# A change to a kernel

A Trainium2 kernel in Tile for eight cores. Each change is traced through the code before it is run; then its result is given, and at the end why.

## The inputs

From the reference program:

~~~python
D_MODEL = 1024
BATCH = 1
SEQ = 1024
DEPTH = 2
N_A_LAYERS = DEPTH // 2
N_B_LAYERS = DEPTH - N_A_LAYERS
MLSTM_HEADS = 8
MLSTM_QK_DIM = D_MODEL // 2 // MLSTM_HEADS
MLSTM_V_DIM = D_MODEL // MLSTM_HEADS
MLSTM_CHUNK = 64
MLSTM_SPLITS = [MLSTM_HEADS * MLSTM_QK_DIM, MLSTM_HEADS * MLSTM_QK_DIM, MLSTM_HEADS * MLSTM_V_DIM,
                MLSTM_HEADS * MLSTM_V_DIM, MLSTM_HEADS, MLSTM_HEADS]
MLSTM_IN = sum(MLSTM_SPLITS)
FOX_HEADS = 16
FOX_HEAD_DIM = D_MODEL // FOX_HEADS
FOX_BLOCK = 128
D_FF = 2816
CONV_WIDTH = 3
EPS = 1e-6
kernel_name = 'hybrid_mlstm_fox_yoco_trunk'
_drawn_inputs = setup_float32
def setup_float32(seed: int = 0) -> dict:
    key = jax.random.key(0)
    ks = jax.random.split(key, 24)
    D, H = D_MODEL, MLSTM_HEADS
    f32 = jnp.float32
    def nrm(k, shape, scale):
        return jax.random.normal(k, shape, f32) * scale
    def gain(k, shape):
        return 1.0 + 0.05 * jax.random.normal(k, shape, f32)
    x = jax.random.normal(ks[0], (BATCH, SEQ, D), f32)
    norm_mix_pre = gain(ks[1], (DEPTH, D))
    norm_mix_post = gain(ks[2], (DEPTH, D))
    norm_ffn_pre = gain(ks[3], (DEPTH, D))
    norm_ffn_post = gain(ks[4], (DEPTH, D))
    mlstm_w_in = nrm(ks[5], (N_A_LAYERS, D, MLSTM_IN), D ** -0.5)
    mlstm_b_gate = jnp.concatenate([
        nrm(ks[6], (N_A_LAYERS, H), 0.1),
        jax.random.uniform(ks[7], (N_A_LAYERS, H), f32, minval=3.0, maxval=6.0)], axis=-1)
    mlstm_norm = gain(ks[8], (N_A_LAYERS, H * MLSTM_V_DIM))
    mlstm_w_out = nrm(ks[9], (N_A_LAYERS, H * MLSTM_V_DIM, D), (H * MLSTM_V_DIM) ** -0.5)
    kv_norm = gain(ks[10], (D,))
    kv_w = nrm(ks[11], (D, 2 * D + FOX_HEADS), D ** -0.5)
    kv_b_f = jax.random.uniform(ks[12], (FOX_HEADS,), f32, minval=1.0, maxval=6.0)
    fox_w_qg = nrm(ks[13], (N_B_LAYERS, D, 2 * D), D ** -0.5)
    fox_w_out = nrm(ks[14], (N_B_LAYERS, D, D), D ** -0.5)
    ffn_w_up = nrm(ks[15], (DEPTH, D, 2 * D_FF), D ** -0.5)
    ffn_conv_w = nrm(ks[16], (DEPTH, CONV_WIDTH, 2 * D_FF), CONV_WIDTH ** -0.5)
    ffn_conv_b = nrm(ks[17], (DEPTH, 2 * D_FF), 0.02)
    ffn_w_down = nrm(ks[18], (DEPTH, D_FF, D), D_FF ** -0.5)
    return {'x': x, 'norm_mix_pre': norm_mix_pre, 'norm_mix_post': norm_mix_post,
            'norm_ffn_pre': norm_ffn_pre, 'norm_ffn_post': norm_ffn_post,
            'mlstm_w_in': mlstm_w_in, 'mlstm_b_gate': mlstm_b_gate, 'mlstm_norm': mlstm_norm,
            'mlstm_w_out': mlstm_w_out, 'kv_norm': kv_norm, 'kv_w': kv_w, 'kv_b_f': kv_b_f,
            'fox_w_qg': fox_w_qg, 'fox_w_out': fox_w_out, 'ffn_w_up': ffn_w_up,
            'ffn_conv_w': ffn_conv_w, 'ffn_conv_b': ffn_conv_b, 'ffn_w_down': ffn_w_down}
def setup_float32(seed=0):
    import zlib
    import numpy as np
    out = dict(_drawn_inputs(seed))
    spreads = {}
    factors = {}
    for name, (base, spread) in spreads.items():
        noise = np.random.default_rng([zlib.crc32(name.encode()), seed]).standard_normal(out[name].shape)
        drawn = base * np.exp(spread * noise) if base else spread * noise
        out[name] = __import__('jax').numpy.asarray(drawn.astype(out[name].dtype))
    for name, factor in factors.items():
        out[name] = (out[name] * factor).astype(out[name].dtype)
    return out
def setup_inputs():
    return {k: jnp.asarray(v).astype(jnp.bfloat16) for k, v in setup_float32(0).items()}
~~~

## The kernel

This version passes the check below. Parts that the changes do not touch are left out, as marked.

~~~python
from contextlib import ExitStack
from concourse import bass, mybir
F32 = mybir.dt.float32
BF = mybir.dt.bfloat16
ACT = mybir.ActivationFunctionType
ALU = mybir.AluOpType
AX = mybir.AxisListType
G8 = [list(range(8))]
EPS = 1e-6
D = 1024
NEG = -1.0e30
SEGS = ((0, 512), (512, 384), (896, 128))
# ... lines 13 to 16 left out
def kernel(tc, ins, outs):
    nc = tc.nc
    pid = nc.partition_id()
    V, A, P, T, Y = nc.vector, nc.scalar, nc.gpsimd, nc.tensor, nc.sync
    sync_dep = mybir.DependencyInfo(mybir.DependencyClass.Sync, mybir.DependencyReason.DATA)
    with ExitStack() as es:
        cst = es.enter_context(tc.sbuf_pool(name="cst", bufs=1))
        wts = es.enter_context(tc.sbuf_pool(name="wts", bufs=1))
        reg = es.enter_context(tc.sbuf_pool(name="reg", bufs=1))
        rg2 = es.enter_context(tc.sbuf_pool(name="rg2", bufs=1))
        act = es.enter_context(tc.sbuf_pool(name="act", bufs=1))
# ... lines 28 to 37 stand in the diff
            return reg.tile(shape, dt, name=name, tag=name, offset=off)
        def r2tile(shape, dt, name, off):
            return rg2.tile(shape, dt, name=name, tag=name, offset=off)
        def after(inst, *deps):
            for d in deps:
                if d is not None:
                    tc.add_manual_dep(inst.ins, d.ins.name, sync_dep, reason="dma_gate")
            return inst
        A.preload_act_table_set("natural_log_exp_and_others")
        x_sb = cst.tile([128, D], BF, name="x_sb")
        Y.dma_start(out=x_sb[:], in_=ins["x"][0])
        nrow = cst.tile([40, 128], BF, name="nrow")
        A.dma_start(out=nrow[0:16, :], in_=ins["norm_mix_pre"].rearrange("l (k p) -> (l k) p", p=128))
# ... lines 51 to 59 left out
        bgb = cst.tile([128, 16], BF, name="bgb")
        Y.dma_start(out=bgb[:], in_=ins["mlstm_b_gate"][0:1, :].partition_broadcast(128))
        mnw = cst.tile([128, 128], BF, name="mnw")
        Y.dma_start(out=mnw[:], in_=ins["mlstm_norm"][0:1, :].partition_broadcast(128))
        ones = cst.tile([128, 128], F32, name="ones")
        V.memset(ones[:], 1.0)
        idf = cst.tile([128, 128], F32, name="idf")
        P.affine_select(idf[:], ones[:], pattern=[[-1, 128]], compare_op=ALU.is_equal, fill=0.0, base=0, channel_multiplier=1)
        idb = cst.tile([128, 128], BF, name="idb")
        V.tensor_copy(idb[:], idf[:])
        mhalf = cst.tile([128, 8], F32, name="mhalf")
        V.memset(mhalf[:], -0.5)
        def rstd(src, name):
            r = sml.tile([128, src.shape[-1]], F32, name=name)
            P.tensor_tensor(r[:], src, mhalf[:, 0 : src.shape[-1]], ALU.pow)
            return r
        def diag(r, name, r2=None):
            d = tmp.tile([128, 128], BF, name=name, tag=name)
            if r2 is None:
                V.tensor_scalar(d[:], idb[:], r, None, ALU.mult)
            else:
                V.tensor_scalar(d[:], idb[:], r, r2, ALU.mult, ALU.mult)
            return d
        def junk():
            return tmp.tile([128, 1024], BF, name="jk", tag="jk", bufs=1)
        def warm(n):
            w = tp_tile([128, 512], F32, "warm")
            for _ in range(n):
                T.matmul(w[:], idb[:], x_sb[:, 0:512], start=True, stop=True)
        def stats(proj, wb, name, xres=None):
            st = sml.tile([128, 3, 4], F32, name="st")
            V.memset(st[:, :, 3:4], 0.0)
            V.memset(st[:, 0, 3:4], EPS)
            yw = act.tile([128, D], BF, name=name + "yw", tag="yw")
            for q, (c, n) in enumerate(SEGS):
                sl = slice(c, c + n)
                y = proj(q)
                ys = tmp.tile([128, 512], BF, name="ys", tag="ys", bufs=1)
                A.copy(ys[:, 0:n], y)
                j = junk()
                A.activation(j[:, 0:n], y, ACT.Square, scale=1.0 / 32, accum_out=st[:, 0, q : q + 1])
                V.tensor_tensor(yw[:, sl], ys[:, 0:n], wb[:, sl], ALU.mult)
# ... lines 102 to 108 stand in the diff
                    V.tensor_tensor_reduce(j[:, 0:n], yw[:, sl], yw[:, sl], 1.0 / D, 0.0, ALU.mult, ALU.add, st[:, 1, q : q + 1])
                V.tensor_tensor_reduce(j[:, 0:n], yw[:, sl], xres[:, sl], 2.0 / D, 0.0, ALU.mult, ALU.add, st[:, 2, q : q + 1])
            sm = sml.tile([128, 3], F32, name="sm")
            k = 3 if xres is not None else 1
            V.tensor_reduce(sm[:, 0:k], st[:, 0:k, :], AX.X, ALU.add)
            return yw, sm
        def turned(xb, dB, yw=None, dA=None):
            hps = [tp_tile([128, 4, 128], F32, "hps") for _ in range(2)]
            for kt in range(8):
                sl = slice(kt * 128, kt * 128 + 128)
                o = hps[kt // 4][:, kt % 4, :]
                T.matmul(o, xb[:, sl], dB[:], start=True, stop=yw is None)
# ... lines 121 to 131 stand in the diff
            s1 = sml.tile([128, 1], F32, name="s1")
            V.scalar_tensor_tensor(s1[:], u[:], r[:], s0, ALU.mult, ALU.add)
            t1 = sml.tile([128, 1], F32, name="t1")
            V.tensor_scalar(t1[:], s1[:], 0.0, EPS, ALU.max, ALU.add)
            r2 = rstd(t1[:], "r2")
            dB = diag(r2[:], "dB")
            dA = diag(r[:], "dA", r2[:])
            return r, yw, s1, turned(xb, dB, yw, dA)
        def update(r, yw, xres, name):
            x1 = xres if name != "a" else act.tile([128, D], F32, name=name + "x", tag="xr")
            x1b = act.tile([128, D], BF, name=name + "xb", tag="xb")
            V.scalar_tensor_tensor(x1[:], yw[:], r[:], xres[:], ALU.mult, ALU.add)
            A.copy(x1b[:], x1[:])
            return x1, x1b
        def gather(hps, wcol):
            halls = [rtile([128, 8, 256], BF, f"hall{p}", p * 4096) for p in range(4)]
            srcs = [r2tile([128, 256], BF, f"hs{p}", 512 * p) for p in range(4)]
            if wcol is None:
                for p in range(2):
                    A.copy(srcs[p][:], hps[0][:, 2 * p : 2 * p + 2, :])
                    V.tensor_copy(srcs[2 + p][:], hps[1][:, 2 * p : 2 * p + 2, :])
            else:
                for p in range(2):
                    for q in range(2):
                        kt = 2 * p + q
                        A.activation(
                            srcs[p][:, q * 128 : q * 128 + 128], hps[0][:, kt, :], ACT.Copy, scale=ncol[:, wcol + kt : wcol + kt + 1]
                        )
                    V.tensor_tensor(
                        srcs[2 + p][:].rearrange("p (k t) -> p k t", k=2),
                        hps[1][:, 2 * p : 2 * p + 2, :],
                        ncol[:, wcol + 4 + 2 * p : wcol + 6 + 2 * p].unsqueeze(2).broadcast_to([128, 2, 128]),
# ... lines 164 to 174 left out
        def hrhs(halls, kt, hf):
            o = (kt % 2) * 128
            return halls[kt // 2][:, 4 * hf : 4 * hf + 4, o : o + 128]
        def hlhs(halls, kt, r):
            o = (kt % 2) * 128
            return halls[kt // 2][:, r, o : o + 128]
# ... lines 181 to 184 left out
        def out_proj(mixA, wo, then=None):
            def seg(q):
                c, n = SEGS[q]
                y = mm_tile("yo")
                for r in range(8):
                    m = T.matmul(y[:, 0:n], mixA[:, r, :], wo[:, r, c : c + n], start=r == 0, stop=r == 7)
                if q == 0 and then:
                    then(m)
                return y[:, 0:n]
            return seg
# ... lines 195 to 223 left out
        PAIRS = {0: ((0, 1), (2, 3)), 1: ((0, 1), (2, 3), (4, 5), (6, 7))}
        def piece(i, hf):
            t0 = max(128 * i, 512 * hf)
# ... lines 227 to 235 left out
        s0 = cst.tile([128, 1], F32, name="s0")
# ... lines 237 to 243 left out
        hps = turned(x_sb, dB)
        H = gather(hps, 0)
# ... lines 246 to 252 left out
        mkrb = cst.tile([128, 128], BF, name="mkrb")
# ... lines 254 to 262 left out
        vps = [mm_tile("vps0"), mm_tile("vps1")]
        qk = mm_tile("qkps")
        first_mm = None
        for kt in range(8):
            for r in range(8):
                c0 = (r % 4) * 256
                m = T.matmul(vps[r // 4][:, c0 : c0 + 130], hlhs(H, kt, r), win[:, kt, 256:386], start=kt == 0 and c0 % 512 == 0, stop=kt == 7 and c0 % 512 > 0)
                first_mm = first_mm or m
            for hf in range(2):
                T.matmul(qk[:, hf * 512 : hf * 512 + 512], win[:, kt, 0:128], hrhs(H, kt, hf), start=kt == 0, stop=kt == 7)
        after(Y.dma_start(out=win[:, :, 128:256], in_=w_in[:, :, bass.ds(pid * 128 + 2048, 128)]), first_mm)
        wo = [wts.tile([128, 8, D], BF, name="wo0", tag="wo")]
# ... lines 275 to 278 left out
        def load_up(l, c, *dep):
            w = wts.tile([128, 8, 512], BF, name=f"wup{l}_{c}", tag=f"wup{c}")
            src = ins["ffn_w_up"][l].rearrange("(k p) c -> p k c", p=128)
            for gv in range(2):
                c0 = gv * 2816 + c * 256
                after(Y.dma_start(out=w[:, :, gv * 256 : gv * 256 + 256], in_=src[:, :, c0 : c0 + 256]), *dep)
            return w
        def load_down(l, c, *dep):
            w = rtile([128, 2, D], BF, f"wdn{l}_{c}", c * 4096)
            src = ins["ffn_w_down"][l].rearrange("(f p) d -> p f d", p=128)
            after(Y.dma_start(out=w[:], in_=src[:, 2 * c : 2 * c + 2, :]), *dep)
            return w
        wpost = []
        def load_wpost(nm, l, *dep):
            t = cst.tile([128, D], BF, name=f"{nm}{l}", tag="wpost", bufs=2)
            after(Y.dma_start(out=t[:], in_=ins[nm][l : l + 1, :].partition_broadcast(128)), *dep)
            wpost.append(t)
# ... lines 296 to 302 stand in the diff
        bfx = cst.tile([128, 2], BF, name="bfx")
        Y.dma_start(out=bfx[:], in_=ins["kv_b_f"].rearrange("(o c) -> o c", o=1)[:, bass.ds(pid * 2, 2)].partition_broadcast(128))
        load_wpost("norm_ffn_post", 0)
        wup[0] += [load_up(0, 1)]
        wkq = wts.tile([128, 8, 514], BF, name="wkq", tag="wqk")
        kvw = ins["kv_w"].rearrange("(k p) c -> p k c", p=128)
        qgw = ins["fox_w_qg"][0].rearrange("(k p) c -> p k c", p=128)
        Y.dma_start(out=wkq[:, :, 0:128], in_=kvw[:, :, bass.ds(pid * 128, 128)])
        Y.dma_start(out=wkq[:, :, 128:256], in_=kvw[:, :, bass.ds(pid * 128 + 1024, 128)])
        Y.dma_start(out=wkq[:, :, 256:258], in_=kvw[:, :, bass.ds(pid * 2 + 2048, 2)])
        Y.dma_start(out=wkq[:, :, 258:386], in_=qgw[:, :, bass.ds(pid * 128 + 1024, 128)])
        Y.dma_start(out=wkq[:, :, 386:514], in_=qgw[:, :, bass.ds(pid * 128, 128)])
        wup[0] += [load_up(0, c) for c in range(2, 4)]
        mnh = cst.tile([128, 128], F32, name="mnh")
        sgw = r2tile([128, 8, 128], BF, "sgw", 6208)
        def o_proj(ops, rs):
            for r in rs:
                for kt in range(8):
                    T.matmul(ops[:, r % 4 * 128 : r % 4 * 128 + 128], hlhs(H, kt, r), win[:, kt, 128:256], start=kt == 0, stop=kt == 7)
        vaug = r2tile([128, 8, 130], BF, "vaug", 4096)
        V.memset(vaug[:, :, 128:129], 1.0)
        bgf = cst.tile([128, 2], F32, name="bgf")
# ... lines 325 to 327 left out
        for rg in range(2):
            pv = vps[rg][:].rearrange("p (r c) -> p r c", c=256)
            V.tensor_tensor(
                gz[:, 4 * rg : 4 * rg + 4, :], pv[:, :, 128:130], bgf[:].unsqueeze(1).broadcast_to([128, 4, 2]), ALU.add
            )
        opa = tp_tile([128, 512], F32, "opa")
        o_proj(opa, (0, 1))
        lf = log_sigmoid(gz[:, :, 1], 8, "lm")
        for rg in range(2):
            pv = vps[rg][:].rearrange("p (r c) -> p r c", c=256)
            A.copy(vaug[:, rg * 4 : rg * 4 + 4, 0:128], pv[:, :, 0:128])
        qT = rtile([64, D], BF, "qT", 24576)
        kT = rtile([64, D], BF, "kT", 26624)
        V.tensor_scalar(qT[:, 0:512], qk[0:64, 0:512], 0.125, None, ALU.mult)
# ... lines 342 to 345 left out
        a3 = sml.tile([128, 24], BF, name="a3")
        split3(ac[:], lambda k: a3[:, 8 * k : 8 * k + 8], "sa")
        atp = tp_tile([24, 128], BF, "atp")
        T.transpose(atp[:], a3[:], idb[:])
        aT = sml.tile([24, 128], BF, name="aT")
        V.tensor_copy(aT[:], atp[:])
        abc = mm_tile("abc")
        for b in range(8):
            T.matmul(abc[:, b * 128 : b * 128 + 128], sel24[:, b, :], aT[:], start=True, stop=True)
        opb = mm_tile("opb")
        o_proj(opb, (4, 5, 6, 7))
        tpn = tp_tile([128, 40], BF, "tpn")
        T.transpose(tpn[:], nrow[:], idb[:40, :40])
        Mb = rtile([128, D], F32, "Mb", 16384)
        for hf in range(2):
            sl = slice(hf * 512, hf * 512 + 512)
            V.tensor_tensor_scan(
                Mb[:, sl], ones[:, 0:1].broadcast_to([128, 512]), abc[:, sl], 0.0 if hf == 0 else Mb[:, 511:512], ALU.mult, ALU.max
            )
        A.copy(kT[:, 0:512], qk[64:128, 0:512])
        A.activation(qT[:, 512:1024], qk[0:64, 512:1024], ACT.Copy, scale=0.125)
# ... lines 367 to 379 stand in the diff
            for i in PAIRS[hf][pi]:
                t0, w = piece(i, hf)
                T.matmul(ps[:, o : o + w], kT[:, 128 * i : 128 * i + 128], qT[:, t0 : t0 + w], start=True, stop=True)
                A.activation(dx[:, o : o + w], Mb[:, t0 : t0 + w], ACT.Exp, bias=ac[:, i : i + 1], scale=-1.0)
                if 128 * i >= 512 * hf:
                    dd = dx[:, o : o + 128]
                    P.affine_select(dd, dd, pattern=[[1, 128]], compare_op=ALU.is_ge, fill=0.0, base=0, channel_multiplier=-1)
                where[hf][i] = (pt, o, t0)
                o += w
            V.tensor_tensor(pt[:, 0:o], ps[:, 0:o], dx[:, 0:o], ALU.mult)
        def exp_neg_m():
            md = rtile([128, 8, 128], F32, "md", 20480)
            P.tensor_tensor(
                md[:], Mb[:].rearrange("p (j c) -> p j c", c=128), idf[:].unsqueeze(1).broadcast_to([128, 8, 128]), ALU.mult
            )
            def rest():
                mt = sml.tile([128, 8], F32, name="mt")
                V.tensor_reduce(mt[:], md[:], AX.X, ALU.add)
                V.tensor_tensor(mt[:], Ff[:, 0, :], mt[:], ALU.add)
# ... lines 399 to 411 stand in the diff
            den = sml.tile([128, 4], F32, name="den")
# ... lines 413 to 421 stand in the diff
            return rstd(den[:], "r4")
        def head_out(hf, nps, ff):
            hs = tmp.tile([128, 4, 128], BF, name="hs", tag="ho")
# ... lines 425 to 431 stand in the diff
            if hf == 0:
                V.tensor_copy(hsT[:, 0:4, :], tv)
                return None
            return A.copy(hsT[:, 4:8, :], tv)
# ... lines 436 to 472 stand in the diff
            hb = act.tile([128, 8, 2], BF, name=name + "hb", tag="hb")
            for g in range(2):
                gate_dma = V.tensor_tensor(
                    hb[:, 4 * g : 4 * g + 4, :],
                    hps[g][:, :, 126:128],
                    ncol[:, wcol + 4 * g : wcol + 4 * g + 4].unsqueeze(2).broadcast_to([128, 4, 2]),
                    ALU.mult,
                )
# ... lines 481 to 485 left out
            hT = r2tile([128, 8, 130], BF, name + "hT", 5632)
            V.tensor_tensor(
                hT[:, 4:8, 2:130], hps[1][:], ncol[:, wcol + 4 : wcol + 8].unsqueeze(2).broadcast_to([128, 4, 128]), ALU.mult
            )
            for kt in range(4):
                A.activation(hT[:, kt, 2:130], hps[0][:, kt, :], ACT.Copy, scale=ncol[:, wcol + kt : wcol + kt + 1])
            warm(6)
# ... lines 493 to 495 left out
            gall = r2tile([128, 22, 128], BF, name + "g", 0)
            def gate(c, ys):
                gl = tmp.tile([128, 2, 128], F32, name="gl", tag="gl")
                A.activation(gl[:], ys[0][:], ACT.Gelu_apprx_tanh)
                (V if c == NCH - 1 else P).tensor_tensor(gall[:, 2 * c : 2 * c + 2, :], gl[:], ys[1][:], ALU.mult)
            prev = None
            for c in range(NCH):
                u = mm_tile("up")
# ... lines 504 to 512 left out
                for gv in range(2):
# ... lines 514 to 516 left out
                    for q in range(2):
                        ft = gv * 22 + 2 * c + q
                        w0, w1, w2, wb = (cw[l][:, j, ft : ft + 1] for j in range(4))
                        if gv == 0:
                            A.activation(y[:, q, :], us[:, q, 2:130], ACT.Identity, bias=wb, scale=w2)
                        else:
                            (V if c == NCH - 1 else P).tensor_scalar(y[:, q, :], us[:, q, 2:130], w2, wb, ALU.mult, ALU.add)
                    for q in range(2):
                        ft = gv * 22 + 2 * c + q
                        w0, w1, w2, wb = (cw[l][:, j, ft : ft + 1] for j in range(4))
                        V.scalar_tensor_tensor(y[:, q, :], us[:, q, 1:129], w1, y[:, q, :], ALU.mult, ALU.add)
                    for q in range(2):
                        ft = gv * 22 + 2 * c + q
                        w0, w1, w2, wb = (cw[l][:, j, ft : ft + 1] for j in range(4))
                        V.scalar_tensor_tensor(y[:, q, :], us[:, q, 0:128], w0, y[:, q, :], ALU.mult, ALU.add)
# ... lines 532 to 535 left out
            A.preload_act_table_set("natural_log_exp_and_others")
            def seg(q):
                c, n = SEGS[q]
                y2 = mm_tile("ydn")
                for f in range(22):
                    T.matmul(y2[:, 0:n], gall[:, f, :], wdn[l][f // 2][:, f % 2, c : c + n], start=f == 0, stop=f == 21)
                return y2[:, 0:n]
            return seg, res
        wdn = []
        def mid0(halo):
            wup[0] += [load_up(0, c, halo) for c in range(6, NCH)]
            wdn.append([load_down(0, c, halo) for c in range(NCH)])
            wo.append(wts.tile([128, 8, D], BF, name="wo1", tag="wo"))
            load_wpost("norm_mix_post", 1)
            load_wo(wo[1], ins["fox_w_out"][0], halo)
# ... lines 551 to 573 stand in the diff
        bfxf = cst.tile([128, 2], F32, name="bfxf")
        V.tensor_copy(bfxf[:], bfx[:])
        c6 = act.tile([128, 8, 2, 32], BF, name="c6")
        V.memset(c6[:], 0.0)
# ... lines 578 to 587 stand in the diff
        kTh = [rtile([99, D], BF, f"kTh{h}", 16384 + 2048 * h) for h in range(2)]
        qTh = [[rtile([99, 512], BF, f"qTh{h}{hf}", 20480 + 1024 * (2 * h + hf)) for hf in range(2)] for h in range(2)]
        for h in range(2):
            P.memset(kTh[h][64:96, :], 0.0)
            P.memset(kTh[h][64:65, :], 1.0)
# ... lines 593 to 678 stand in the diff
                jb = 4 * hf + jj
                for i in range(jb + 1):
                    pt, o, t0 = where2[h, hf, i]
                    c = o + 128 * jb - t0
                    T.matmul(op[:, jj, 0:65], pt[:, c : c + 128], va2[:, i, h, 0:65], start=i == 0, stop=i == jb)
            rs = sml.tile([128, 4], F32, name="rs")
            V.reciprocal(rs[:], op[:, :, 64])
            for jj in range(4):
                V.scalar_tensor_tensor(
                    og[hf][:, jj, h * 64 : h * 64 + 64], op[:, jj, 0:64], rs[:, jj : jj + 1], sg[:, 4 * hf + jj, h * 64 : h * 64 + 64], ALU.mult, ALU.mult
                )
        def turn(hf):
            tpt = tp_tile([128, 512], BF, "ogt")
# ... lines 692 to 714 stand in the diff
        r = rstd(sm[:, 0:1], "r1")
        outv = outs[0][0].rearrange("(r p) f -> p r f", p=128)
        fins = [rtile([128, 8, 512], BF, f"fin{p}", 8192 * p) for p in range(2)]
        xo = act.tile([128, D], BF, name="xo", tag="xb")
        for p in range(2):
            sl = slice(p * 512, p * 512 + 512)
            V.scalar_tensor_tensor(xo[:, sl], yw[:, sl], r[:], x3[:, sl], ALU.mult, ALU.add)
        with tc.collective(replica_groups=G8, shared_outs=[f[:] for f in fins], sems=2) as cc:
# ... lines 723 to 732 left out
~~~

## The check

Each version is built for the chip and then run in the instruction-level simulator with its race detector on. The run must end, and the outputs must be finite and agree with the reference within bounds. A version can fail by a data race, a semaphore race, a deadlock, NaN or inf, wrong values, a read of memory that it has not written, or a refusal by the build. The simulator fills memory that was never written with NaN and refuses most reads of bytes that still belong to an earlier tile. Tile gives a tile its slot at its first write; tiles of one tag take their slots in the order in which the code first writes them, while other ready work may be reordered; a deadlock over slots is found when the kernel is built.

## Change 1, to the kernel above

~~~diff
--- before.py
+++ after.py
@@ -28,10 +28,18 @@
         tmp = es.enter_context(tc.sbuf_pool(name="tmp", bufs=2))
         sml = es.enter_context(tc.sbuf_pool(name="sml", bufs=2))
         es.enter_context(tc.manual_schedule())
-        mmp = es.enter_context(tc.psum_pool(name="mmp", bufs=3))
+        mmp = es.enter_context(tc.psum_pool(name="mmp", bufs=1))
         tpp = es.enter_context(tc.psum_pool(name="tpp", bufs=2))
-        def mm_tile(name):
-            return mmp.tile([128, 1024], F32, name=name, tag="mm")
+        turn_of = {"mm": 0, "lo": 0, "hi": 0}
+        def mm_tile(name, k=None):
+            if k is None:
+                k = turn_of["mm"]
+            turn_of["mm"] = k + 1
+            return mmp.tile([128, 1024], F32, name=f"{name}_{k}", offset=4096 * (k % 3))
+        def bank(name, which):
+            k = turn_of[which]
+            turn_of[which] += 1
+            return mmp.tile([128, 512], F32, name=f"{name}_{which}{k}", offset=2048 * (k % 3 + (3 if which == "hi" else 0)))
         def tp_tile(shape, dt, name):
             return tpp.tile(shape, dt, name=name, tag="tp")
         def rtile(shape, dt, name, off):
@@ -102,7 +110,7 @@
                 if xres is None:
                     continue
                 j = tmp.tile([128, 512], BF, name="jv", tag="jv", bufs=1)
-                if q == 2:
+                if q:
                     j2 = junk()
                     A.activation(j2[:, 0:n], yw[:, sl], ACT.Square, scale=1.0 / 32, accum_out=st[:, 1, q : q + 1])
                 else:
@@ -121,11 +129,9 @@
                 if yw is not None:
                     T.matmul(o, yw[:, sl], dA[:], start=False, stop=True)
             return hps
-        def post(proj, xres, xb, s0, wb, name, fill=None):
+        def post(proj, xres, xb, s0, wb, name):
             yw, sm = stats(proj, wb, name, xres)
-            if fill:
-                fill()
-            warm(10)
+            warm(8)
             r = rstd(sm[:, 0:1], "r1")
             u = sml.tile([128, 1], F32, name="u")
             V.scalar_tensor_tensor(u[:], sm[:, 1:2], r[:], sm[:, 2:3], ALU.mult, ALU.add)
@@ -296,7 +302,7 @@
         load_wpost("norm_mix_post", 0)
         load_wo(wo[0], ins["mlstm_w_out"][0])
         wup = [[load_up(0, 0)]]
-        cwr = act.tile([44, 2, 4, 128], BF, name="cwr", tag="yw")
+        cwr = act.tile([44, 2, 4, 128], BF, name="cwr", tag="xb")
         for l in range(2):
             Y.dma_start(out=cwr[:, l, 0:3, :], in_=ins["ffn_conv_w"][l].rearrange("j (t p) -> t j p", p=128))
             Y.dma_start(out=cwr[:, l, 3, :], in_=ins["ffn_conv_b"][l].rearrange("(t p) -> t p", p=128))
@@ -367,13 +373,12 @@
         A.copy(kT[:, 512:1024], qk[64:128, 512:1024])
         th = act.tile([128, D], BF, name="th", tag="xr")
         A.activation(th[:, 0:512], opa[:], ACT.Tanh, scale=0.5)
-        A.activation(th[:, 512:1024], opb[:, 0:512], ACT.Tanh, scale=0.5)
         hsT = r2tile([128, 8, 128], BF, "hsT", 0)
         hsA = r2tile([128, 8, 128], BF, "hsA", 2048)
         where = [{}, {}]
         enm = act.tile([128, 8], F32, name="enm")
-        def st_unit(hf, pi):
-            ps = mm_tile("stp")
+        def st_unit(hf, pi, k=None):
+            ps = mm_tile("stp", k)
             dx = rtile([128, D], BF, f"dx{pi % 2}", 28672 + 2048 * (pi % 2))
             pt = rtile([128, D], BF, f"pt{hf}{pi}", 32768 + 2048 * (2 * hf + pi))
             o = 0
@@ -399,13 +404,17 @@
                 A.activation(enm[:], mt[:], ACT.Exp, scale=-1.0)
             return rest
         def num(hf):
-            nps = [mm_tile("nps")] if hf == 0 else [mm_tile("npa"), mm_tile("npb")]
+            if hf == 0:
+                nps = [mm_tile("nps")]
+            else:
+                nps = [mmp.tile([128, 512], F32, name=f"np{g}", offset=4096 + 2048 * g) for g in range(2)]
             for jj in range(4):
                 jb = 4 * hf + jj
                 for i in range(jb + 1):
                     pt, o, t0 = where[hf][i]
                     c = o + 128 * jb - t0
-                    T.matmul(nps[jj // 2 if hf else 0][:, jj * 256 : jj * 256 + 129], pt[:, c : c + 128], vaug[:, i, 0:129], start=i == 0, stop=i == jb)
+                    o2 = jj % 2 * 256 if hf else jj * 256
+                    T.matmul(nps[jj // 2 if hf else 0][:, o2 : o2 + 129], pt[:, c : c + 128], vaug[:, i, 0:129], start=i == 0, stop=i == jb)
             return nps
         def head_norm(hf, nps):
             ss4 = sml.tile([128, 4], F32, name="ss4")
@@ -413,9 +422,10 @@
             for jj in range(4):
                 nv = nps[jj // 2 if hf else 0][:].rearrange("p (j c) -> p j c", c=256)
                 j = junk()
-                A.activation(j[:, 0:128], nv[:, jj, 0:128], ACT.Square, accum_out=ss4[:, jj : jj + 1])
+                A.activation(j[:, 0:128], nv[:, jj % 2 if hf else jj, 0:128], ACT.Square, accum_out=ss4[:, jj : jj + 1])
                 if jj == 1 or jj == 3:
-                    A.activation(den[:, jj - 1 : jj + 1], nv[:, jj - 1 : jj + 1, 128], ACT.Abs)
+                    j0 = 0 if hf else jj - 1
+                    A.activation(den[:, jj - 1 : jj + 1], nv[:, j0 : j0 + 2, 128], ACT.Abs)
             V.tensor_tensor(den[:], den[:], enm[:, 4 * hf : 4 * hf + 4], ALU.max)
             V.scalar_tensor_tensor(den[:], den[:], EPS, den[:], ALU.mult, ALU.mult)
             V.scalar_tensor_tensor(den[:], ss4[:], 1.0 / 128, den[:], ALU.mult, ALU.add)
@@ -425,7 +435,7 @@
             tpt = tp_tile([128, 512], BF, "hst")
             for jj in range(4):
                 nv = nps[jj // 2 if hf else 0][:].rearrange("p (j c) -> p j c", c=256)
-                V.scalar_tensor_tensor(hs[:, jj, :], nv[:, jj, 0:128], ff[:, jj : jj + 1], sgw[:, 4 * hf + jj, :], ALU.mult, ALU.mult)
+                V.scalar_tensor_tensor(hs[:, jj, :], nv[:, jj % 2 if hf else jj, 0:128], ff[:, jj : jj + 1], sgw[:, 4 * hf + jj, :], ALU.mult, ALU.mult)
             for jj in range(4):
                 T.transpose(tpt[:, jj * 128 : jj * 128 + 128], hs[:, jj, :], idb[:])
             tv = tpt[:].rearrange("p (j c) -> p j c", c=128)
@@ -436,37 +446,37 @@
         st_unit(0, 0)
         st_unit(0, 1)
         m_rest = exp_neg_m()
+        A.activation(th[:, 512:1024], opb[:, 0:512], ACT.Tanh, scale=0.5)
+        V.tensor_scalar(mnh[:], mnw[:], 0.5, None, ALU.mult)
+        V.scalar_tensor_tensor(
+            sgw[:], th[:].rearrange("p (r c) -> p r c", c=128), 1.0, mnh[:].unsqueeze(1).broadcast_to([128, 8, 128]), ALU.add, ALU.mult
+        )
         st_unit(1, 0)
         n0 = num(0)
         st_unit(1, 1)
         st_unit(1, 2)
-        st_unit(1, 3)
+        st_unit(1, 3, 12)
         m_rest()
         f0 = head_norm(0, n0)
-        V.tensor_scalar(mnh[:], mnw[:], 0.5, None, ALU.mult)
-        V.scalar_tensor_tensor(
-            sgw[:], th[:].rearrange("p (r c) -> p r c", c=128), 1.0, mnh[:].unsqueeze(1).broadcast_to([128, 8, 128]), ALU.add, ALU.mult
-        )
         n1 = num(1)
+        f1 = head_norm(1, n1)
         head_out(0, n0, f0)
-        f1 = head_norm(1, n1)
         ev = head_out(1, n1, f1)
         A.preload_act_table_set("gelu_apprx_tanh_and_others")
         a2a(hsA[:], hsT[:])
         wup[0] += [load_up(0, c, ev) for c in (4, 5)]
+        cw = []
+        for l in range(2):
+            c = cst.tile([128, 4, 44], F32, name=f"cw{l}")
+            cwp = tp_tile([128, 4, 44], BF, "cwp")
+            for g in range(4):
+                T.transpose(cwp[:, g, :], cwr[:, l, g, :], idb[:44, :44])
+            V.tensor_copy(c[:], cwp[:])
+            cw.append(c)
         V.tensor_copy(ncol[:, 16:40], tpn[:, 16:40])
         for kt in range(8):
             V.tensor_scalar(wkq[:, kt, 0:258], wkq[:, kt, 0:258], ncol[:, 32 + kt : 33 + kt], None, ALU.mult)
             V.tensor_scalar(wkq[:, kt, 258:514], wkq[:, kt, 258:514], ncol[:, 8 + kt : 9 + kt], None, ALU.mult)
-        cw = []
-        def conv_cols():
-            for l in range(2):
-                c = cst.tile([128, 4, 44], F32, name=f"cw{l}")
-                cwp = tp_tile([128, 4, 44], BF, "cwp")
-                for g in range(4):
-                    T.transpose(cwp[:, g, :], cwr[:, l, g, :], idb[:44, :44])
-                V.tensor_copy(c[:], cwp[:])
-                cw.append(c)
         hal = act.tile([128, 9, 16], BF, name="hal")
         V.memset(hal[:, 0:1, :], 0.0)
         def ffn(hps, l, wcol, name, mid, upd):
@@ -551,23 +561,29 @@
         def mid1(halo):
             load_wpost("norm_ffn_post", 1)
             wdn.append([load_down(1, c, halo) for c in range(NCH)])
-        warm(8)
-        r, yw, s1, hps = post(out_proj(hsA, wo[0]), x_sb, x_sb, s0[:], wpost[0], "a", conv_cols)
+        warm(5)
+        r, yw, s1, hps = post(out_proj(hsA, wo[0]), x_sb, x_sb, s0[:], wpost[0], "a")
         y1, (x1, x1b) = ffn(hps, 0, 16, "f0", mid0, lambda: update(r, yw, x_sb, "a"))
         r, yw, s2, hps = post(y1, x1, x1b, s1[:], wpost[1], "b")
         H = gather(hps, None)
         warm(9)
         x2, x2b = update(r, yw, x1, "b")
-        vps = [mm_tile("vps0"), mm_tile("vps1")]
-        kps = mm_tile("kps")
+        vps = [mmp.tile([128, 1024], F32, name=f"fvps{g}", offset=4096 * g) for g in range(2)]
+        kps = [mmp.tile([128, 512], F32, name=f"fkps{g}", offset=8192 + 2048 * g) for g in range(2)]
         first_mm = None
         for kt in range(8):
             for r_ in range(8):
                 c0 = (r_ % 4) * 256
-                m = T.matmul(vps[r_ // 4][:, c0 : c0 + 130], hlhs(H, kt, r_), wkq[:, kt, 128:258], start=kt == 0 and c0 % 512 == 0, stop=kt == 7 and c0 % 512 > 0)
+                m = T.matmul(
+                    vps[r_ // 4][:, c0 : c0 + 130],
+                    hlhs(H, kt, r_),
+                    wkq[:, kt, 128:258],
+                    start=kt == 0 and c0 % 512 == 0,
+                    stop=kt == 7 and c0 % 512 > 0,
+                )
                 first_mm = first_mm or m
             for hf in range(2):
-                T.matmul(kps[:, hf * 512 : hf * 512 + 512], wkq[:, kt, 0:128], hrhs(H, kt, hf), start=kt == 0, stop=kt == 7)
+                T.matmul(kps[hf][:], wkq[:, kt, 0:128], hrhs(H, kt, hf), start=kt == 0, stop=kt == 7)
         wup.append([load_up(1, c, first_mm) for c in range(NCH)])
         va2 = r2tile([128, 8, 2, 66], BF, "va2", 4096)
         V.memset(va2[:, :, :, 64:65], 2.0)
@@ -578,10 +594,10 @@
         c6v = c6[:].rearrange("p b h c -> p h b c")
         fz = act.tile([128, 2, 8], F32, name="fz")
         for rg in range(2):
-            pv = vps[rg][:].rearrange("p (r c) -> p r c", c=256)
+            pv_ = vps[rg][:].rearrange("p (r c) -> p r c", c=256)
             V.tensor_tensor(
                 fz[:, :, 4 * rg : 4 * rg + 4].rearrange("p h b -> p b h"),
-                pv[:, :, 128:130],
+                pv_[:, :, 128:130],
                 bfxf[:].unsqueeze(1).broadcast_to([128, 4, 2]),
                 ALU.add,
             )
@@ -593,86 +609,93 @@
             for hf in range(2):
                 P.memset(qTh[h][hf][64:96, :], 0.0)
                 P.memset(qTh[h][hf][96:99, :], 1.0)
-        qps = [tp_tile([128, 512], F32, "qps0")]
-        def q_proj(hf, kts):
+        q1 = tp_tile([128, 512], F32, "q1")
+        def q_proj(ps, hf, kts):
             for kt in kts:
-                T.matmul(qps[hf][:, 0:512], wkq[:, kt, 386:514], hrhs(H, kt, hf), start=kt == 0, stop=kt == 7)
-        q_proj(0, range(5))
+                T.matmul(ps[:], wkq[:, kt, 386:514], hrhs(H, kt, hf), start=kt == 0, stop=kt == 7)
+        q_proj(q1, 1, range(5))
         lf2 = log_sigmoid(fz[:].rearrange("p h b -> p (h b)"), 16, "lx")
-        A.copy(kTh[0][0:64, 0:512], kps[0:64, 0:512])
+        A.copy(kTh[0][0:64, 0:512], kps[0][0:64, :])
+        A.copy(kTh[0][0:64, 512:1024], kps[1][0:64, :])
         Cc = cumsum(lf2[:], 2, "lx")
-        q_proj(0, range(5, 8))
-        qps.append(mm_tile("qps1"))
-        q_proj(1, range(4))
-        for rg in range(2):
-            pv = vps[rg][:].rearrange("p (r c) -> p r c", c=256)
-            for h in range(2):
-                A.copy(va2[:, 4 * rg : 4 * rg + 4, h, 0:64], pv[:, :, h * 64 : h * 64 + 64])
-        sg = r2tile([128, 8, 128], BF, "sgx", 6208)
-        gps = mm_tile("gps")
-        def g_proj(rs):
-            for r_ in rs:
-                for kt in range(8):
-                    T.matmul(gps[:, r_ * 128 : r_ * 128 + 128], hlhs(H, kt, r_), wkq[:, kt, 258:386], start=kt == 0, stop=kt == 7)
+        q_proj(q1, 1, range(5, 8))
+        A.copy(kTh[1][0:64, 0:512], kps[0][64:128, :])
+        A.copy(kTh[1][0:64, 512:1024], kps[1][64:128, :])
+        A.activation(qTh[0][1][0:64, :], q1[0:64, :], ACT.Copy, scale=0.125)
+        A.activation(qTh[1][1][0:64, :], q1[64:128, :], ACT.Copy, scale=0.125)
+        q0 = mmp.tile([128, 512], F32, name="q0", offset=8192)
+        q_proj(q0, 0, range(4))
         nC = sml.tile([128, 2, 8], F32, name="nC")
         V.tensor_scalar(nC[:], Cc[:], -1.0, None, ALU.mult)
         split3(nC[:], lambda k: c6v[:, :, :, k], "sc")
         ctp = tp_tile([35, 1024], BF, "ctp")
         for b in range(8):
             T.transpose(ctp[:, b * 128 : b * 128 + 128], c6[:, b, :, :].rearrange("p h c -> p (h c)")[:, 0:35], idb[:])
-        q_proj(1, range(4, 8))
-        V.tensor_copy(kTh[1][0:64, 0:512], kps[64:128, 0:512])
-        A.copy(kTh[0][0:64, 512:1024], kps[0:64, 512:1024])
-        A.copy(kTh[0][96:99, 0:512], ctp[0:3, 0:512])
-        V.tensor_copy(kTh[1][96:99, 0:512], ctp[32:35, 0:512])
-        A.copy(kTh[0][96:99, 512:1024], ctp[0:3, 512:1024])
-        V.tensor_copy(kTh[1][96:99, 512:1024], ctp[32:35, 512:1024])
-        A.activation(qTh[0][1][0:64, :], qps[1][0:64, 0:512], ACT.Copy, scale=0.125)
-        A.activation(kTh[1][0:64, 512:1024], kps[64:128, 512:1024], ACT.Copy)
-        A.activation(qTh[1][1][0:64, :], qps[1][64:128, 0:512], ACT.Copy, scale=0.125)
-        A.activation(qTh[0][0][0:64, :], qps[0][0:64, :], ACT.Copy, scale=0.125)
-        A.activation(qTh[1][0][0:64, :], qps[0][64:128, :], ACT.Copy, scale=0.125)
+        q_proj(q0, 0, range(4, 8))
+        V.tensor_copy(kTh[0][96:99, 0:512], ctp[0:3, 0:512])
+        V.tensor_copy(kTh[0][96:99, 512:1024], ctp[0:3, 512:1024])
+        A.copy(kTh[1][96:99, :], ctp[32:35, :])
+        for rg in range(2):
+            pv_ = vps[rg][:].rearrange("p (r c) -> p r c", c=256)
+            for h in range(2):
+                A.copy(va2[:, 4 * rg : 4 * rg + 4, h, 0:64], pv_[:, :, h * 64 : h * 64 + 64])
+        A.preload_act_table_set("exp_and_others")
+        A.activation(qTh[0][0][0:64, :], q0[0:64, :], ACT.Copy, scale=0.125)
+        A.activation(qTh[1][0][0:64, :], q0[64:128, :], ACT.Copy, scale=0.125)
+        sg = r2tile([128, 8, 128], BF, "sgx", 6208)
+        gps = [tp_tile([128, 512], F32, "gps0"), mmp.tile([128, 512], F32, name="gps1", offset=10240)]
+        def g_proj(r_):
+            for kt in range(8):
+                T.matmul(
+                    gps[r_ // 4][:, r_ % 4 * 128 : r_ % 4 * 128 + 128], hlhs(H, kt, r_), wkq[:, kt, 258:386], start=kt == 0, stop=kt == 7
+                )
+        def g_out(g):
+            th = junk()
+            A.activation(th[:, 0:512], gps[g][:], ACT.Tanh, scale=0.5)
+            P.tensor_scalar(sg[:, 4 * g : 4 * g + 4, :].rearrange("p r c -> p (r c)"), th[:, 0:512], 1.0, None, ALU.add)
         def pass1(h, hf):
-            mx = sml.tile([128, 4], F32, name="mx")
-            def block(jj):
-                jb = 4 * hf + jj
-                ps = mm_tile("s1")
-                w = 128 * jb + 128
-                for c0 in range(0, w, 512):
-                    cn = min(512, w - c0)
-                    last = c0 + cn == w
-                    T.matmul(
-                        ps[:, c0 : c0 + cn], qTh[h][hf][:, 128 * jj : 128 * jj + 128], kTh[h][:, c0 : c0 + cn], start=True, stop=not last
-                    )
-                    if last:
-                        T.matmul(ps[:, w - 128 : w], idb[:], mkrb[:], start=False, stop=True)
-                V.tensor_reduce(mx[:, jj : jj + 1], ps[:, 0:w], AX.X, ALU.max)
+            mx = sml.tile([128, 4, 2], F32, name="mx")
+            nmb = sml.tile([128, 4], BF, name="nmb")
+            def block(jj, c0):
+                w = min(512, 128 * (4 * hf + jj) + 128 - c0)
+                last = c0 == 512 * hf
+                ps = bank("s1", "lo")
+                T.matmul(ps[:, 0:w], qTh[h][hf][:, 128 * jj : 128 * jj + 128], kTh[h][:, c0 : c0 + w], start=True, stop=not last)
+                if last:
+                    T.matmul(ps[:, w - 128 : w], idb[:], mkrb[:], start=False, stop=True)
+                V.tensor_reduce(mx[:, jj, c0 // 512 : c0 // 512 + 1], ps[:, 0:w], AX.X, ALU.max)
+            def neg():
+                if hf:
+                    V.tensor_tensor(mx[:, :, 0], mx[:, :, 0], mx[:, :, 1], ALU.max)
+                V.tensor_scalar(nmb[:], mx[:, :, 0], -1.0, None, ALU.mult)
             def rows():
-                nmb = sml.tile([128, 4], BF, name="nmb")
-                V.tensor_scalar(nmb[:], mx[:], -1.0, None, ALU.mult)
                 mr = tp_tile([128, 512], F32, "mr")
                 for jj in range(4):
                     T.matmul(mr[64:65, jj * 128 : jj * 128 + 128], nmb[:, jj : jj + 1], idb[:], start=True, stop=True)
                 A.copy(qTh[h][hf][64:65, :], mr[64:65, :])
-            return [lambda jj=jj: block(jj) for jj in range(4)], rows
+            blocks = [lambda jj=jj, c0=c0: block(jj, c0) for jj in range(4) for c0 in ((0, 512) if hf else (0,))]
+            return blocks, neg, rows
         og = [tmp.tile([128, 4, 128], BF, name=f"og{hf}", tag="ho") for hf in range(2)]
         ogT = r2tile([128, 8, 128], BF, "ogT", 0)
         where2 = {}
         def pass2(h, hf):
-            def pair(pi):
-                ps = mm_tile("s2")
-                pt = rtile([128, D], BF, f"pf{h}{pi}", 24576 + 2048 * (4 * h + pi))
+            def group(gi, ids):
+                ps = bank("s2", "hi")
+                pt = rtile([128, 512], BF, f"pf{h}{gi}", 24576 + 1024 * (8 * h + gi))
                 o = 0
-                for i in PAIRS[hf][pi]:
+                for i in ids:
                     t0, w = piece(i, hf)
                     dg = 128 * i >= 512 * hf
-                    T.matmul(ps[:, o : o + w], kTh[h][:, 128 * i : 128 * i + 128], qTh[h][hf][:, t0 - 512 * hf : t0 - 512 * hf + w], start=True, stop=not dg)
+                    T.matmul(
+                        ps[:, o : o + w], kTh[h][:, 128 * i : 128 * i + 128], qTh[h][hf][:, t0 - 512 * hf : t0 - 512 * hf + w], start=True, stop=not dg
+                    )
                     if dg:
                         T.matmul(ps[:, o : o + 128], idb[:], mktb[:], start=False, stop=True)
                     where2[h, hf, i] = (pt, o, t0)
                     o += w
                 A.activation(pt[:, 0:o], ps[:, 0:o], ACT.Exp)
-            return [lambda pi=pi: pair(pi) for pi in range(len(PAIRS[hf]))]
+            ids = ((0,), (1,), (2, 3)) if hf == 0 else ((0,), (1,), (2,), (3,), (4,), (5,), (6, 7))
+            return [lambda gi=gi, x=x: group(gi, x) for gi, x in enumerate(ids)]
         def pv(h, hf):
             op = tp_tile([128, 4, 66], F32, "op")
             for jj in range(4):
@@ -692,23 +715,49 @@
             for jj in range(4):
                 T.transpose(tpt[:, jj * 128 : jj * 128 + 128], og[hf][:, jj, :], idb[:])
             A.copy(ogT[:, 4 * hf : 4 * hf + 4, :], tpt[:].rearrange("p (j c) -> p j c", c=128))
-        (a00, r00), (a10, r10), (a01, r01), (a11, r11) = pass1(0, 0), pass1(1, 0), pass1(0, 1), pass1(1, 1)
-        b00, b10, b01, b11 = pass2(0, 0), pass2(1, 0), pass2(0, 1), pass2(1, 1)
-        def g_out():
-            th = junk()
-            A.activation(th[:], gps[:], ACT.Tanh, scale=0.5)
-            P.tensor_scalar(sg[:].rearrange("p r c -> p (r c)"), th[:], 1.0, None, ALU.add)
-        g = [lambda k=k: g_proj((k,)) for k in range(8)]
-        order = [g[0], g[1], a01[0], g[2], a01[1], g[3], a01[2], g[4], a01[3], g[5], a11[0], r01, g[6], a11[1], g[7], g_out, b01[0]]
-        order += [a11[2], b01[1], a11[3], b01[2], a00[0], r11, b01[3], a00[1], b11[0], a00[2], b11[1], a00[3], lambda: pv(0, 1)]
-        order += [b11[2], r00, a10[0], b11[3], a10[1], b00[0], a10[2], b00[1], a10[3], lambda: pv(1, 1), r10, lambda: pv(0, 0)]
-        order += [b10[0], b10[1], lambda: turn(1), lambda: pv(1, 0), lambda: turn(0)]
-        for step in order:
-            step()
+        def weave(*lists):
+            steps = sorted((k / len(x), n, k) for n, x in enumerate(lists) for k in range(len(x)))
+            for _, n, k in steps:
+                lists[n][k]()
+        (a01, n01, r01), (a11, n11, r11), (a00, n00, r00), (a10, n10, r10) = (pass1(h, hf) for hf in (1, 0) for h in (0, 1))
+        b01, b11, b00, b10 = (pass2(h, hf) for hf in (1, 0) for h in (0, 1))
+        g = [lambda k=k: g_proj(k) for k in range(8)]
+        for k in range(4):
+            g[k]()
+        weave(a01[0:4], g[4:6])
+        g_out(0)
+        weave(a01[4:8], g[6:8])
+        n01()
+        a11[0]()
+        g_out(1)
+        a11[1]()
+        r01()
+        weave(a11[2:8], b01[0:5])
+        n11()
+        weave(a00[0:2], b01[5:6])
+        r11()
+        weave(a00[2:4], b01[6:7], b11[0:2])
+        n00()
+        a10[0]()
+        r00()
+        pv(0, 1)
+        weave(a10[1:4], b11[2:6])
+        n10()
+        b11[6]()
+        b00[0]()
+        r10()
+        weave(b00[1:3], b10[0:1])
+        pv(1, 1)
+        b10[1]()
+        b10[2]()
+        turn(1)
+        pv(0, 0)
+        pv(1, 0)
+        turn(0)
         A.preload_act_table_set("gelu_apprx_tanh_and_others")
         ogA = r2tile([128, 8, 128], BF, "ogA", 2048)
         a2a(ogA[:], ogT[:])
-        warm(8)
+        warm(6)
         r, yw, s3, hps = post(out_proj(ogA, wo[1]), x2, x2b, s2[:], wpost[2], "c")
         y3, (x3, _) = ffn(hps, 1, 24, "f1", mid1, lambda: update(r, yw, x2, "c"))
         yw, sm = stats(y3, wpost[3], "l")
~~~

### Trace

1. Hunks in diff order.
 - PSUM: `mmp` goes to `bufs=1` with explicit offsets 0/4096/8192. `bank` places 2 KiB tiles in 0..6143 ("lo") or 6144..12287 ("hi").
 - `stats`: `if q:` sends the Square of segment 1 to ScalarE as well; writes `j2`, `st[:,1,1]`.
 - `post`: `fill` removed, `warm(8)`.
 - `cwr`: tag `yw` becomes `xb`.
 - `st_unit` takes `k`; the Tanh of `opb` moves later.
 - `num`, `head_norm`, `head_out`: for `hf==1` two one-bank tiles, index `jj % 2`.
 - mLSTM order: `sgw` earlier, `f1` before `head_out(0)`, the `cw` build before the `ncol` copy of `tpn`.
 - Fox: `fvps`, `fkps`, `q1`, `q0`, `gps` are new or re-homed PSUM tiles; some copies change engine; table preload `exp_and_others`.
 - `pass1` works in 512-column blocks; `pass2` in groups with 1 KiB `pf` tiles; a `weave` schedule.

2. PSUM space. `mmp` reaches 8192+4096 = 12288 bytes, `tpp` is 2 x 2048 = 4096. The sum is 16384, exactly the 16 KiB per partition. Each `bank` tile and each `tp` tile is one 2 KiB bank. It fits, with no bank shared by two live tiles if overlaps are ordered.

3. mLSTM `mm` numbering: `vps0` 0, `vps1` 1, `qkps` 2, `abc` 3, `opb` 4, `st(0,0)` 5, `st(0,1)` 6, `st(1,0)` 7, `nps` 8, `st(1,1)` 9, `st(1,2)` 10, `st(1,3)` forced to 12. Slots: 5→2, 6→0, 7→1, 8→2, 9→0, 10→1, 12→0. Number 11 would hit slot 2, where `nps` lives until `head_out(0, n0, f0)`; forcing 12 avoids it. `st(1,0)` reuses `opb`'s slot, and the moved Tanh of `opb` stands before it. `np0`/`np1` at 4096/6144 reuse `st(1,2)`, already read by its `V.tensor_tensor`. Left-out lines could contain another `mm_tile`, but the printed count is consistent.

4. `num(1)`: `o2 = jj % 2 * 256`, width 129, so jj=0..3 gives tile 0 at 0, 256 and tile 1 at 0, 256. The second group's start clears bits of a finished group, not data. `head_norm` reads `nv[:, jj % 2, 0:128]`, and `nv[:, 0:2, 128]` at jj=1 and 3 fills `den[:, 0:2]` and `den[:, 2:4]`. For hf=0 the old indices remain. `r4`, `den`, `ss4` have two buffers for `f0` and `f1`. Indices agree.

5. `sgw` needs `th` whole: both Tanh writes precede it. Its first reader, `head_out(0)`, is later. Good.

6. Does the moved `cw` build deadlock on `tp`? `tpn` holds one of two slots until `V.tensor_copy(ncol[:, 16:40], tpn[:, 16:40])`, now after the `cwp` tiles. `hst`(0), `hst`(1), `cwp`0, `cwp`1 must then share the other slot. `hst`(0) ends with a VectorE copy, `hst`(1) with `A.copy`, each `cwp` with `V.tensor_copy(c[:], cwp[:])`. Each release comes before the next tile's first write, and none waits for `tpn`. A strict two-slot rotation would instead put `hst`(1) on `tpn`'s slot and close a cycle through VectorE; slots, however, come from a free pool, so the single free slot serves in turn. Closed on that allocation.

7. `cwr` under `xb`: 2048 bytes, same as `x1b`. The next `xb` tile is written by `update(..., "a")`, after the `cw` transposes. `cw` is complete before `ffn`. All `post` calls match the new signature.

8. `stats`: for q=1,2 ScalarE squares with scale 1/32, hence a factor 1/1024 = 1/D. `st[:,1,q]` is written on every q, and `j` stays a `jv` tile for the cross term. Correct.

9. Fox PSUM overlaps. `fkps0` (8192) is last read by the `kTh[1][0:64, 0:512]` copy; `q0` at 8192 is written after it. `fkps1` (10240) is read before `gps1`, first written at `g[4]`. `fvps0/1` are last read by the `va2` copies, before the first "lo" bank in `a01[0]`. "hi" banks at 6144, 8192, 10240 need `fvps1`, `q0`, `gps1` released; `b01[0]` follows `g_out(1)`, so all are. `tp`: `q1` and `ctp` are read before `gps0`; `gps0` is read by `g_out(0)` before `r01`'s `mr`. No inversion.

10. Operands written? `kTh` rows 0:64 by four copies, 64:96 by `P.memset`, 96:99 from `ctp`. `qTh` rows 0:64 from `q1`/`q0`, the rest memset, row 64 rewritten by `rows`. Besides these memsets GpSimd computes here only on `th` and `sg`, all in SBUF, so no PSUM there. The Ln work in `log_sigmoid` precedes the `exp_and_others` preload; the Trainium skill's page "ScalarE: Activation LUTs" places both exp and tanh in that set.

11. `pass1`, hf=1, jj=0: c0=0 gives w=min(512,640)=512, no mask; c0=512 gives w=128, mask on columns 0:128. jj=3, c0=512: w=512, mask on 384:512. hf=0, jj=1: w=256, mask on 128:256. `n01`, `n11`, `n00`, `n10` each follow all their blocks. hf=0 reads only column 0 of `mx`. `mx` and `nmb`, two buffers each: `a00[0]` follows `n01`; `a10[0]` follows `n11`; `n00` follows `r01`; `n10` follows `r11`. `rows` always follows its blocks, and every `b` group follows its `rows`.

12. `pass2` widths: hf=1 groups 0..4 are 512, group 5 is 384, (6,7) is 256+128=384; hf=0 gives 512, 384, 384, taking `piece` to end at the half's edge. All fit one bank. `pf` offsets end at 24576+1024*15 = 39936, inside the region `load_down` already uses (to 45056).

13. Reuse of `pf10`: `weave(b00[1:3], b10[0:1])` runs `b00[1]`, `b10[0]`, `b00[2]`, and only then `pv(1, 1)`, which reads the hf=1 `pf10`. Does `b10[0]` overwrite or deadlock? It makes a new tile with the same tag, so its Exp waits for release of the old one, that is for TensorE's `pv(1,1)`. TensorE order: `b10[0]` into hi bank 16, `b00[2]` into 17, `pv(1,1)`. Bank 16 needs 13 (`b11[6]`), bank 17 needs 14 (`b00[0]`); both Exps precede the blocked one on ScalarE. `pv(1,1)` needs the `b11` Exps, earlier too, and an `op` slot, freed by VectorE or by `r10`'s copy. So ScalarE waits on TensorE, and TensorE on nothing behind that wait: no cycle. The old code had the same shape: `yw`, sharing `cwr`'s tag, was written in `stats` before `conv_cols` read `cwr`, so the builder accepts a write whose slot is freed by later code on another engine, if that code waits on nothing behind the write.

14. Other reuses: `b00[0]` follows `pv(0,1)`; `b10[1]`, `b10[2]` follow `pv(1,1)`. `where2` is keyed by hf, so the lookups do not mix. `og` halves are complete before `turn(1)` and `turn(0)`.

15. Accumulation flags: `q1` and `q0` are split over kt, but other TensorE work between goes to different banks. `gps` groups finish one by one. After fox, `yo` at offsets 0/4096/8192 follows all reads of `bank` tiles.

16. Weighing: no wrong index, unwritten read or unordered overlap appears. The riskiest new access is the Exp of `b10[0]` into `pf10`; TensorE's independence from the blocked ScalarE queue closes it. Next is the `cwp` pair under a live `tpn`, closed by free-pool slots. The forecast is a pass, with residual risk of a slot deadlock.

Verdict before the run: it passes the check (chance of passing: 77 in 100).

### Result

The version passed the check.

## Why change 1 passed

A near version deadlocked:

~~~text
concourse.bass_interp.DeadlockException: Deadlock detected!
Tile stp_11_554 (needed by I-557, InstMatmult from kernel.py::386) is waiting for a slot of tag 'offset=8192 bytes=4096 bufs=1 align_bytes=32' of pool 'mmp' (bufs=1); all of that tag's slots are held by nps_8_525.
If the tiles on a line above must be live at the same time, raise bufs= for their tag or give some of them another tag.
If tiles on the same bytes must be live at the same time, give one of them other bytes, for example with offset= or a larger ring window.
Core 0, ins I-560, InstMatmult from kernel.py::386 deadlocked waiting for instruction I-557, InstMatmult from kernel.py::386 to start in instruction I-560
[cut]
~~~

From that version to this one (the hunks that bear on the fault; 3 others are left out):

~~~diff
--- before.py
+++ after.py
@@ -32,7 +32,8 @@
         tpp = es.enter_context(tc.psum_pool(name="tpp", bufs=2))
         turn_of = {"mm": 0, "lo": 0, "hi": 0}
-        def mm_tile(name):
-            k = turn_of["mm"]
-            turn_of["mm"] += 1
+        def mm_tile(name, k=None):
+            if k is None:
+                k = turn_of["mm"]
+            turn_of["mm"] = k + 1
             return mmp.tile([128, 1024], F32, name=f"{name}_{k}", offset=4096 * (k % 3))
         def bank(name, which):
@@ -377,6 +378,6 @@
         where = [{}, {}]
         enm = act.tile([128, 8], F32, name="enm")
-        def st_unit(hf, pi):
-            ps = mm_tile("stp")
+        def st_unit(hf, pi, k=None):
+            ps = mm_tile("stp", k)
             dx = rtile([128, D], BF, f"dx{pi % 2}", 28672 + 2048 * (pi % 2))
             pt = rtile([128, D], BF, f"pt{hf}{pi}", 32768 + 2048 * (2 * hf + pi))
@@ -404,5 +405,8 @@
             return rest
         def num(hf):
-            nps = [mm_tile("nps")] if hf == 0 else [mm_tile("npa"), mm_tile("npb")]
+            if hf == 0:
+                nps = [mm_tile("nps")]
+            else:
+                nps = [mmp.tile([128, 512], F32, name=f"np{g}", offset=4096 + 2048 * g) for g in range(2)]
             for jj in range(4):
                 jb = 4 * hf + jj
@@ -450,5 +456,5 @@
         st_unit(1, 1)
         st_unit(1, 2)
-        st_unit(1, 3)
+        st_unit(1, 3, 12)
         m_rest()
         f0 = head_norm(0, n0)
~~~

The easiest place to break was slot 2 of the hand-placed PSUM pool. `nps` is `mm` number 8, so it sits at offset 4096 * (8 % 3) = 8192, and VectorE reads it last in `head_out(0, n0, f0)`.

In the near version the fourth `st_unit(1, ...)` takes number 11, and 11 % 3 is 2 again. The message names that pair: `stp_11_554` waits for the slot at `offset=8192`, held by `nps_8_525`.

The wait cannot end. By the code, `V.tensor_tensor(pt[:, 0:o], ps[:, 0:o], dx[:, 0:o], ALU.mult)` needs the blocked matmul, and `head_out`'s reads of `nps` stand later on VectorE. `tc.manual_schedule()`, which keeps VectorE's instructions in the order written, closes the cycle; the VectorE leg is likely, since the message names only tiles and TensorE instructions.

`st_unit(1, 3, 12)` moves the tile to offset 0, whose tile 9 is read by an earlier VectorE multiply. The two half-size `np` tiles at 4096 and 6144 matter too: as `mm` tiles after 12 they would be 13 and 14, and 14 lands on `nps` again (not run).

The starting kernel allocated `mm` with `bufs=3` and no fixed offsets, so `stp` could take any free slot.

On a chip. No chip run of this version is shown, and a pass in the simulator leaves that open.

The trace in hindsight. Step 3 decided it: its recount, 8→2, 11→2 and 12→0, is exactly the collision that the near version's message shows, and it also places `np0` and `np1` on the slot of number 10. It rests on no `mm_tile` standing in left-out lines; the printed `stp_11` and `nps_8` bear that numbering out.

Step 16 ranked the Exp of `b10[0]` first, while the near run failed at step 3's place. Recounted, step 13 holds: hi bank 16 needs 13, bank 17 needs 14. The pass settles for the check the doubt over `pf10` and that over the `cwp` tiles under a live `tpn` in step 6.

To carry over. When a rotating PSUM pool becomes fixed offsets chosen by a counter modulo 3, number every tile and check that none lands on one whose last reader stands later on an engine that must first serve the new tile.
